# Splitting the first turned chunk of x into two halves at kernel start, so that the first matmul can begin after the first half

A Trainium2 kernel in raw Bass, reviewed for correctness before it was run.

## The reference

~~~python
import jax, jax.numpy as jnp
from jax import lax
import numpy as np
D_MODEL = 2048
BATCH = 1
SEQ = 256
DEPTH = 2
MIX_WIDTH = D_MODEL
HEAD_DIM = 128
ATTN_WIDTH = MIX_WIDTH // 2
N_HEADS = ATTN_WIDTH // HEAD_DIM
POOL_WIDTH = MIX_WIDTH - ATTN_WIDTH
POOL_WINDOWS = (2, 4, 8, 16)
N_POOL_GROUPS = len(POOL_WINDOWS)
POOL_GROUP = POOL_WIDTH // N_POOL_GROUPS
IN_WIDTH = 3 * ATTN_WIDTH + POOL_WIDTH
DILATED_CONFIGS = ((128, 1), (512, 4), (2048, 16))
Q_BLOCK = 64
ROPE_DIM = HEAD_DIM // 4
ROPE_THETA = 500000.0
D_FF = 4 * D_MODEL
EPS = 1e-6
NEG_BIG = -1e30
kernel_name = "hybrid_dilated_attn_multiscale_pool_encoder"
def rms_norm(x, g):
    xf = x.astype(jnp.float32)
    y = xf * lax.rsqrt(jnp.mean(xf * xf, axis=-1, keepdims=True) + EPS)
    return (y * g.astype(jnp.float32)).astype(x.dtype)
def partial_rope(x, positions):
    half = ROPE_DIM // 2
    inv_freq = jnp.power(ROPE_THETA, -jnp.arange(0, ROPE_DIM, 2, dtype=jnp.float32) / ROPE_DIM)
    ang = positions.astype(jnp.float32)[..., None] * inv_freq
    cos = jnp.cos(ang)[:, :, None, :]
    sin = jnp.sin(ang)[:, :, None, :]
    xr = x[..., :ROPE_DIM].astype(jnp.float32)
    x1, x2 = xr[..., :half], xr[..., half:]
    rot = jnp.concatenate([x1 * cos - x2 * sin, x2 * cos + x1 * sin], axis=-1)
    return jnp.concatenate([rot.astype(x.dtype), x[..., ROPE_DIM:]], axis=-1)
def dilated_window_attention(q, k, v, window, dilation):
    B, S, H, Dh = q.shape
    half = window // (2 * dilation)
    L = S // dilation
    nb = -(-L // Q_BLOCK)
    Lp = nb * Q_BLOCK
    kw = Q_BLOCK + 2 * half
    def to_sub(t):
        t = t.reshape(B, L, dilation, H, Dh).transpose(0, 2, 3, 1, 4)
        return jnp.pad(t, ((0, 0), (0, 0), (0, 0), (0, Lp - L), (0, 0)))
    qs, ks, vs = to_sub(q), to_sub(k), to_sub(v)
    qb = qs.reshape(B, dilation, H, nb, Q_BLOCK, Dh) * (Dh ** -0.5)
    pad = ((0, 0), (0, 0), (0, 0), (half, half), (0, 0))
    idx = jnp.arange(nb)[:, None] * Q_BLOCK + jnp.arange(kw)[None, :]
    kb = jnp.take(jnp.pad(ks, pad), idx, axis=3)
    vb = jnp.take(jnp.pad(vs, pad), idx, axis=3)
    s = jnp.einsum('brhnqd,brhnkd->brhnqk', qb, kb).astype(jnp.float32)
    key_pos = idx - half
    q_pos = jnp.arange(nb)[:, None] * Q_BLOCK + jnp.arange(Q_BLOCK)[None, :]
    rel = key_pos[:, None, :] - q_pos[:, :, None]
    valid = (jnp.abs(rel) <= half) & (key_pos[:, None, :] >= 0) & (key_pos[:, None, :] < L)
    s = jnp.where(valid, s, NEG_BIG)
    m = jnp.max(s, axis=-1, keepdims=True)
    p = jnp.exp(s - m)
    den = jnp.sum(p, axis=-1, keepdims=True)
    o = jnp.einsum('brhnqk,brhnkd->brhnqd', p.astype(vb.dtype), vb).astype(jnp.float32) / den
    lse = (m + jnp.log(den))[..., 0]
    o = o.reshape(B, dilation, H, Lp, Dh)[:, :, :, :L].transpose(0, 3, 1, 2, 4).reshape(B, S, H, Dh)
    lse = lse.reshape(B, dilation, H, Lp)[:, :, :, :L].transpose(0, 3, 1, 2).reshape(B, S, H)
    return o, lse
def dilated_mixture_attention(q, k, v):
    outs, lses = [], []
    for window, dilation in DILATED_CONFIGS:
        o, lse = dilated_window_attention(q, k, v, window, dilation)
        outs.append(o)
        lses.append(lse)
    w = jax.nn.softmax(jnp.stack(lses, axis=0), axis=0)
    out = jnp.sum(w[..., None] * jnp.stack(outs, axis=0), axis=0)
    return out.astype(q.dtype)
def multiscale_pool(u, w_pool, pool_scale):
    B, S, _ = u.shape
    uf = u.reshape(B, S, N_POOL_GROUPS, POOL_GROUP).astype(jnp.float32)
    c = jnp.pad(jnp.cumsum(uf, axis=1), ((0, 0), (1, 0), (0, 0), (0, 0)))
    pos = jnp.arange(S)
    outs = []
    for g, win in enumerate(POOL_WINDOWS):
        lo = jnp.clip(pos - win // 2, 0, S)
        hi = jnp.clip(pos + win // 2, 0, S)
        cnt = (hi - lo).astype(jnp.float32)[None, :, None]
        mean = (c[:, hi, g] - c[:, lo, g]) / cnt
        outs.append(mean - uf[:, :, g])
    pooled = jnp.stack(outs, axis=2).astype(u.dtype)
    y = jnp.einsum('bsgc,gcd->bsgd', pooled, w_pool)
    return y.reshape(B, S, POOL_WIDTH) * pool_scale
def hybrid_layer(x, positions, g_mix_pre, w_in, g_attn_out, w_pool, pool_scale, g_pool_out,
                 w_out, g_mix_post, g_ffn_pre, w_up, w_down, g_ffn_post):
    B, S, _ = x.shape
    h = rms_norm(x, g_mix_pre)
    proj = h @ w_in
    q = proj[..., :ATTN_WIDTH].reshape(B, S, N_HEADS, HEAD_DIM)
    k = proj[..., ATTN_WIDTH:2 * ATTN_WIDTH].reshape(B, S, N_HEADS, HEAD_DIM)
    v = proj[..., 2 * ATTN_WIDTH:3 * ATTN_WIDTH].reshape(B, S, N_HEADS, HEAD_DIM)
    u = proj[..., 3 * ATTN_WIDTH:]
    q = partial_rope(q, positions)
    k = partial_rope(k, positions)
    attn = dilated_mixture_attention(q, k, v).reshape(B, S, ATTN_WIDTH)
    pool = multiscale_pool(u, w_pool, pool_scale)
    mixed = jnp.concatenate([rms_norm(attn, g_attn_out), rms_norm(pool, g_pool_out)], axis=-1) @ w_out
    x = x + rms_norm(mixed, g_mix_post)
    f = jnp.square(jax.nn.relu(rms_norm(x, g_ffn_pre) @ w_up)) @ w_down
    return x + rms_norm(f, g_ffn_post)
def setup_inputs(seed: int = 0) -> dict:
    key = jax.random.key(seed)
    ks = jax.random.split(key, 16)
    f32 = jnp.float32
    def gain(k, n):
        return 1.0 + 0.05 * jax.random.normal(k, (DEPTH, n), f32)
    x = jax.random.normal(ks[0], (BATCH, SEQ, D_MODEL), f32)
    positions = jnp.broadcast_to(jnp.arange(SEQ, dtype=jnp.int32), (BATCH, SEQ))
    return {
        "x": x,
        "positions": positions,
        "g_mix_pre": gain(ks[1], D_MODEL),
        "w_in": jax.random.normal(ks[2], (DEPTH, D_MODEL, IN_WIDTH), f32) * D_MODEL ** -0.5,
        "g_attn_out": gain(ks[3], ATTN_WIDTH),
        "w_pool": jax.random.normal(ks[4], (DEPTH, N_POOL_GROUPS, POOL_GROUP, POOL_GROUP), f32) * POOL_GROUP ** -0.5,
        "pool_scale": 1.0 + 0.1 * jax.random.normal(ks[5], (DEPTH, POOL_WIDTH), f32),
        "g_pool_out": gain(ks[6], POOL_WIDTH),
        "w_out": jax.random.normal(ks[7], (DEPTH, MIX_WIDTH, D_MODEL), f32) * MIX_WIDTH ** -0.5,
        "g_mix_post": gain(ks[8], D_MODEL),
        "g_ffn_pre": gain(ks[9], D_MODEL),
        "w_up": jax.random.normal(ks[10], (DEPTH, D_MODEL, D_FF), f32) * D_MODEL ** -0.5,
        "w_down": jax.random.normal(ks[11], (DEPTH, D_FF, D_MODEL), f32) * D_FF ** -0.5,
        "g_ffn_post": gain(ks[12], D_MODEL),
    }
def reference(x, positions, g_mix_pre, w_in, g_attn_out, w_pool, pool_scale, g_pool_out,
              w_out, g_mix_post, g_ffn_pre, w_up, w_down, g_ffn_post):
    for l in range(DEPTH):
        x = hybrid_layer(x, positions, g_mix_pre[l], w_in[l], g_attn_out[l], w_pool[l],
                         pool_scale[l], g_pool_out[l], w_out[l], g_mix_post[l], g_ffn_pre[l],
                         w_up[l], w_down[l], g_ffn_post[l])
    return x
_drawn_inputs = setup_inputs
def setup_inputs(seed=0):
    import zlib
    import numpy as np
    out = dict(_drawn_inputs(seed))
    spreads = {}
    factors = {}
    for name, (base, spread) in spreads.items():
        noise = np.random.default_rng([zlib.crc32(name.encode()), seed]).standard_normal(out[name].shape)
        drawn = base * np.exp(spread * noise) if base else spread * noise
        out[name] = __import__('jax').numpy.asarray(drawn.astype(out[name].dtype))
    for name, factor in factors.items():
        out[name] = (out[name] * factor).astype(out[name].dtype)
    return out
~~~

## The kernel before

This version passed the check below.

Parts that the change does not touch are left out, as marked.

~~~python
import numpy as np
import concourse.bass as bass
from concourse import mybir
F32 = mybir.dt.float32
F32R = mybir.dt.float32r
I32 = mybir.dt.int32
ALU = mybir.AluOpType
ACT = mybir.ActivationFunctionType
AX = mybir.AxisListType
P = 128
D = 2048
SEQ = 256
DEPTH = 2
T = SEQ // P
HALF_W = D // 2
HEADS = HALF_W // 128
WINDOWS = (2, 4, 8, 16)
GROUP = HALF_W // len(WINDOWS)
D_FF = 4 * D
ROPE = 32
THETA = 500000.0
EPS = 1e-6
NEG_BIG = -1e30
CH = 512
KT = D // P
PAIRS = 4
FF_GROUPS = D_FF // D
UNITS_A = 8
CHUNKS = D // CH
HU_B1 = 2 * UNITS_A
HU_B2 = HU_B1 + CHUNKS
HU_F = HU_B2 + CHUNKS
HU_GROUP = 4 * CHUNKS
HU_LAYER = HU_F + FF_GROUPS * HU_GROUP
ACC_B1 = UNITS_A
ACC_B2 = ACC_B1 + CHUNKS
ACC_F = ACC_B2 + CHUNKS
ACC_LAYER = ACC_F + FF_GROUPS * 2 * CHUNKS
TB_QK = 4
TB_H2 = 12
TB_F = 16
TB_LAYER = TB_F + 1
XG_O = 0
XG_LAYER = 4
SQ_B2 = 4
SQ_H2 = 12
SQ_F = 20
SQ_LAYER = 28
RS_X1, RS_P, RS_A, RS_POST1, RS_X2, RS_POST2 = 0, 2, 3, 4, 6, 8
RS_LAYER = 10
COL_X1, COL_P, COL_A, COL_POST1, COL_X2, COL_POST2 = 0, 2, 4, 6, 8, 10
G_MIX, G_FFN, G_ATTN, G_POOL, G_SCALE, G_LAYER = 0, 16, 32, 40, 48, 56
def mix_order(t, c):
    return 4 * (c // 2) + 2 * t + c % 2
def ff_order(t, c):
    return 2 * c + t
def post_order(h, t, c):
    return (mix_order(t, c) - (mix_order(t, c) > 5)) if h else min(ff_order(t, c), 6)
POST_LAYER = 14
POST_SLOT = {(1, 0, 3): 0, (1, 1, 2): 1, (1, 1, 3): 0, (0, 0, 3): 0, (0, 1, 3): 1}
LAST_LAYER = 2
EDGE = max(WINDOWS) // 2
RING = 2 * PAIRS
RAW = PAIRS
XG_SLOTS = 2
T_INIT = POST_LAYER // 2
def trunc_bits(v, bits):
    m, e = np.frexp(v)
    return float(np.ldexp(np.trunc(np.ldexp(m, bits)), int(e) - bits))
def build(nc, x_in, positions, g_mix_pre, w_in, g_attn_out, w_pool, pool_scale, g_pool_out,
          w_out, g_mix_post, g_ffn_pre, w_up, w_down, g_ffn_post, out):
    top = [((nc.sbuf_base + 31) // 32) * 32]
    def region(nbytes):
        at = top[0]
        top[0] += (nbytes + 31) // 32 * 32
        assert top[0] <= nc.sbuf_usable_end, top[0]
        return at
    def at(name, shape, dtype, offset):
        return nc.alloc_sbuf_tensor_at(name, shape, dtype, offset=offset)
    def own(name, shape, dtype=F32):
        return at(name, shape, dtype, region(4 * int(np.prod(shape[1:]))))
    x = own("x", [P, T, D])
    raw = own("raw", [P, RAW, 2 * CH])
# ... lines 84 to 118 left out
    junk = at("junk", [P, CH], F32, r_qkv + 4 * T * CH)
    h_f = at("h_f", [P, T, 4, P], F32, r_qkv + 8 * T * CH)
    act_f = at("act_f", [P, T, CH], F32, r_qkv)
    r_post = region(4 * D)
# ... lines 123 to 133 left out
    gains_half = own("gains_half", [P, 3, DEPTH + 1, KT // 2])
    gain = own("gain", [P, G_LAYER])
    cos_t = own("cos_t", [P, T, ROPE // 2])
    sin_t = own("sin_t", [P, T, ROPE // 2])
    pos_i = own("pos_i", [P, T], I32)
    ss_x = own("ss_x", [P, T, CHUNKS])
    ss_post = own("ss_post", [P, T, CHUNKS])
    mean_sq = own("mean_sq", [P, 12])
    rstd = own("rstd", [P, 12])
    neg_max = own("neg_max", [P, HEADS, T])
    den = own("den", [P, HEADS, T])
    rden = own("rden", [P, HEADS, T])
    minus_half = own("minus_half", [P, 2])
    minus_one = own("minus_one", [P, 1])
    ones = own("ones", [P, 1])
    warm = own("warm", [P, 1])
    rt = [own(f"rt{n}", [P, T, ROPE // 2]) for n in range(6)]
    rt_i = own("rt_i", [P, T, ROPE // 2], I32)
    pos_f = own("pos_f", [P, T])
    freq = own("freq", [P, ROPE // 2])
    acc_pair = [nc.alloc_psum_tensor(f"acc_pair{t}", [P, 2, CH], F32) for t in range(T)]
    acc_bank = [pair[:, 0, :] for pair in acc_pair]
    s_bank = [pair[:, 1, :] for pair in acc_pair]
    t_bank = [nc.alloc_psum_tensor(f"t_bank{n}", [P, CH], F32) for n in range(2)]
    o_bank = nc.alloc_psum_tensor("o_bank", [P, CH], F32)
    ssa_bank = nc.alloc_psum_tensor("ssa_bank", [P, CH], F32)
    sem = nc.alloc_semaphore
    gains_loaded, others_loaded, pos_loaded = (sem("gains_loaded"), sem("others_loaded"),
                                               sem("pos_loaded"))
    ones_made, warm_done = sem("ones_made"), sem("warm_done")
    x_loaded = [sem(f"x_loaded{n}") for n in range(2 * CHUNKS)]
    raw_loaded = [sem(f"raw_loaded{p}") for p in range(RAW)]
    raw_used, h_f_ready = sem("raw_used"), sem("h_f_ready")
    pool_w_loaded = sem("pool_w_loaded")
    post_row_loaded = sem("post_row_loaded")
    stored = sem("stored")
    hi_made, lo_made, w_used = sem("hi_made"), sem("lo_made"), sem("w_used")
    acc_done = sem("acc_done")
    acc_free = [sem(f"acc_free{t}") for t in range(T)]
    tb_done = [sem(f"tb_done{n}") for n in range(2)]
    tb_free = [sem(f"tb_free{n}") for n in range(2)]
    x_ready, xg_ready = sem("x_ready"), sem("xg_ready")
    st_hi, st_lo = sem("st_hi"), sem("st_lo")
    h_hi_made, h_lo_made = sem("h_hi_made"), sem("h_lo_made")
    sq_done, mean_ready, rstd_ready = sem("sq_done"), sem("mean_ready"), sem("rstd_ready")
    x_squared = sem("x_squared")
    post_ready, last_ready = sem("post_ready"), sem("last_ready")
    f_ready, fhi_made, flo_made = sem("f_ready"), sem("fhi_made"), sem("flo_made")
    setup_done, gains_turned, gains_ready, gain_ready = (sem("setup_done"), sem("gains_turned"),
                                                         sem("gains_ready"), sem("gain_ready"))
    ident_made, table_step, count_ready, bias_ready = (sem("ident_made"), sem("table_step"),
                                                      sem("count_ready"), sem("bias_ready"))
    angle_ready, rope_table_ready = sem("angle_ready"), sem("rope_table_ready")
    row_done, row_ready = sem("row_done"), sem("row_ready")
    pooled_made, pooled_hi_made = sem("pooled_made"), sem("pooled_hi_made")
    wp_hi_made = sem("wp_hi_made")
    u_step, pooled_ready, y_done = sem("u_step"), sem("pooled_ready"), sem("y_done")
    y_squared, y_hi_made, y_lo_made = sem("y_squared"), sem("y_hi_made"), sem("y_lo_made")
    y_summed, ssy_done = sem("y_summed"), sem("ssy_done")
    rope_step = sem("rope_step")
    qk_hi_made = sem("qk_hi_made")
    s_done, score_ready, max_ready = sem("s_done"), sem("score_ready"), sem("max_ready")
    exp_done, rden_ready, prob_ready = sem("exp_done"), sem("rden_ready"), sem("prob_ready")
    o_done, o_squared, o_summed = sem("o_done"), sem("o_squared"), sem("o_summed")
    ssa_done = sem("ssa_done")
    def h_cols(t):
        return slice(t * P, (t + 1) * P)
    def c_cols(c):
        return slice(c * CH, (c + 1) * CH)
    def halves(row):
        return row.rearrange("p (a n) -> p a n", a=2)
    def in_turn(row):
        return row.rearrange("p (a n) -> p n a", a=2)
    def put_back(row):
        return row.rearrange("p (n a) -> p a n", a=2)
    ld = bass.ds
    def f_out(dst, u, t):
        return dst[:, ld(u * 4, 4), h_cols(t)]
    def f_part(dst, u, b):
        return dst[:, ld(u * 4 + 2 * b, 2), :]
    def h_pair(l, h, i):
        return 2 * (l * 16 + h * 8 + i)
    def result_stands(eng, t, result, hu):
        if t == 0:
# ... lines 218 to 220 left out
    with nc.Block() as block:
        @block.sync
        def _(sp):
# ... lines 224 to 237 left out
            def load_post_row(g, l):
                src = g[ld(l, 1), :].to_broadcast([P, D])
                sp.dma_start(post_row[:, :], src).then_inc(post_row_loaded, 16)
            def load_group(l, g):
# ... lines 242 to 302 left out
        def _(pe):
            def pair(t, p, hu, half, hi, lo, k0, bank, first, last, result):
# ... lines 305 to 320 left out
                elif end:
                    mm.then_inc(acc_done, 1)
            def unit(hu, result, hi, lo, before=None, tokens_first=False):
                for n in range(4):
                    t, half = (n // 2, n % 2) if tokens_first else (n % 2, n // 2)
                    for p in range(PAIRS):
                        if before is not None:
                            before(n, p)
                        pair(t, p, hu + half, half, hi, lo, 8 * half, acc_bank[t],
                             half == 0, half == 1, result)
            def turned_unit(hu, result, before=None):
                for n in range(4):
                    b, half = n % 2, n // 2
                    if half == 0:
                        pe.wait_ge(acc_free[b], result + 1)
                    for p in range(PAIRS):
                        slot = half * PAIRS + p
                        if before is not None:
                            before(n, p)
                        if b == 0:
# ... lines 341 to 356 left out
            def h_turns(l, h, which):
                for i in which:
                    t, c = i // CHUNKS, i % CHUNKS
                    pe.wait_ge(x_ready, l * 16 + 8 * h + i + 1)
                    if i >= 2:
                        pe.wait_ge(h_lo_made, h_pair(l, h, i - 1))
                    for j in range(4):
                        tr = pe.transpose(t_bank[i % 2][:, h_cols(j)],
                                          x[:, t, c * CH + j * P:c * CH + (j + 1) * P],
                                          ident[:, :])
                    tr.then_inc(tb_done[i % 2], 1)
            def h_first_unit(l, h):
                def before(n, p):
                    if (n, p) == (1, 2):
                        h_turns(l, h, (4, 5))
                    if (n, p) == (2, 1):
                        h_turns(l, h, (6, 7))
                    pe.wait_ge(h_lo_made, h_pair(l, h, 2 * n + p // 2) + p % 2 + 1)
                return before
            pe.sem_inc(w_used, RING)
            for n in range(2):
                pe.sem_inc(acc_free[n], 1)
            def idle_turns(n):
                for j in range(n):
                    pe.transpose(o_bank[:, h_cols(j % 4)], ident[:, :], ident[:, :])
            pe.wait_ge(ident_made, 2)
            idle_turns(10)
            pe.wait_ge(gains_loaded, 16)
            pe.transpose(s_bank[0][:, 0:2 * KT], rows_mix[:, :], ident[0:2 * KT, 0:2 * KT]
                         ).then_inc(gains_turned, 1)
            def x_turn(t, c):
                pe.wait_ge(x_loaded[t * CHUNKS + c], 16)
                if c == 1:
                    pe.wait_ge(h_f_ready, t + 1)
                elif c > 1:
                    pe.wait_ge(h_lo_made, 2 * (2 * (c - 1) + t) + 2)
                for j in range(4):
                    tr = pe.transpose(t_bank[t][:, h_cols(j)],
                                      x[:, t, c * CH + j * P:c * CH + (j + 1) * P], ident[:, :])
                tr.then_inc(tb_done[t], 1)
            def others_turn():
                pe.wait_ge(others_loaded, 16 * 4)
                pe.transpose(ssa_bank[:, 0:5 * KT], rows_others[:, :], ident[0:5 * KT, 0:5 * KT]
                             ).then_inc(gains_turned, 1)
            def first_slot(t, k):
                mm = pe.matmul(acc_bank[t][:, :], h_f[:, t, k, :], in_turn(raw[:, 0, c_cols(k)]),
                               start=k == 0, stop=False)
                if (t, k) == (1, 1):
                    mm.then_inc(raw_used, 1)
            def first_pair(t, s):
                half, p = s // PAIRS, s % PAIRS
                pe.wait_ge(h_lo_made, 2 * (2 * (s // 2) + t) + s % 2 + 1)
                pair(t, p, half, half, h_hi, h_lo, 8 * half, acc_bank[t], False, s == RING - 1, 0)
            x_turn(0, 0)
            idle_turns(6)
            for t in range(T):
                pe.wait_ge(acc_free[t], 1)
            pe.wait_ge(raw_loaded[0], 16)
            pe.wait_ge(h_f_ready, 1)
            first_slot(0, 0)
            x_turn(1, 0)
            first_slot(0, 1)
            pe.wait_ge(h_f_ready, 2)
            first_slot(1, 0)
            first_slot(1, 1)
            pe.sem_inc(w_used, 1)
            x_turn(0, 1)
            first_pair(0, 1)
            x_turn(1, 1)
            first_pair(1, 1)
            for c in range(1, CHUNKS):
                if c == 3:
                    others_turn()
                for t in range(T):
                    first_pair(t, 2 * c)
                    first_pair(t, 2 * c + 1)
                    if c < CHUNKS - 1:
                        x_turn(t, c + 1)
            for l in range(DEPTH):
                hu0 = l * HU_LAYER
                a0 = l * ACC_LAYER
                xg0 = XG_SLOTS + l * XG_LAYER
                if l > 0:
                    unit(hu0, a0, h_hi, h_lo, h_first_unit(l, 0), True)
                def spread_rstd(n, p):
                    if (n, p) == (0, 2):
                        pe.wait_ge(rstd_ready, T + l * RS_LAYER + RS_X1 + T)
                        for t in range(T):
                            mm = pe.matmul(o_bank[:, h_cols(t)],
                                           rstd[:, COL_X1 + t:COL_X1 + t + 1].to_broadcast([P, P]),
                                           ident[:, :], start=True, stop=True)
                        mm.then_inc(row_done, 1)
                turned_unit(hu0 + 2, a0 + 1)
                turned_unit(hu0 + 4, a0 + 2, spread_rstd)
                with pe.Fori(3, 6) as u:
# ... lines 452 to 473 left out
                def turn_qk(c):
                    if c == 0:
                        pe.wait_ge(rope_step, l * 12 + 12)
                    for e in range(2):
# ... lines 478 to 480 left out
                        for n, first_unit in enumerate((2, 4)):
                            for t in range(T):
                                tr = pe.transpose(
                                    t_bank[e][:, n * SEQ + t * P:n * SEQ + (t + 1) * P],
                                    proj[:, first_unit + h // 4, t, h_cols(h % 4)], ident[:, :])
                        tr.then_inc(tb_done[e], 1)
                def scores(c):
                    for e in range(2):
# ... lines 489 to 501 left out
                def turn_probs(c):
                    for e in range(2):
                        pe.wait_ge(prob_ready, l * HEADS + 2 * c + e + 1)
                        pe.wait_ge(tb_free[e], l * 8 + 2 * c + 1)
                        for kt in range(T):
                            for t in range(T):
                                tr = pe.transpose(
                                    t_bank[e][:, kt * SEQ + t * P:kt * SEQ + (t + 1) * P],
                                    probs[:, e, t, :].rearrange("p (n a) -> p a n", a=2)[:, kt, :],
                                    ident[:, :])
                        tr.then_inc(tb_done[e], 1)
                def mix_values(c):
                    if c == 0:
# ... lines 515 to 581 left out
                def turn_f(t):
                    pe.wait_ge(f_ready, l * 32 + t + 1)
                    for j in range(4):
                        tr = pe.transpose(t_bank[t][:, h_cols(j)], act_f[:, t, h_cols(j)],
                                          ident[:, :])
                    tr.then_inc(tb_done[t], 1)
                def group(g, first, last):
                    hu = hu0 + HU_F + g * HU_GROUP
# ... lines 590 to 621 left out
        def _(act):
# ... lines 623 to 627 left out
            def h_hi_pair(bank, g, dst):
                for n in range(2):
                    for j in (2 * n, 2 * n + 1):
                        hi = act.mul(dst[:, j, :], bank[:, h_cols(j)],
                                     gain[:, g + j:g + j + 1])
                    hi.then_inc(h_hi_made, 1)
            def stationary_hi(i, dst, slot, k):
                act.wait_ge(xg_ready, i + 1)
                act.copy(dst, xg[:, slot, :].rearrange("p (k n) -> p k n", k=k)).then_inc(st_hi, 1)
            def h_chunks(l, h, which):
                for i in which:
                    t, c = i // CHUNKS, i % CHUNKS
                    act.wait_ge(tb_done[i % 2], l * TB_LAYER + (0, TB_H2)[h] + i // 2 + 1)
                    h_hi_pair(t_bank[i % 2], (G_MIX, G_FFN)[h] + 4 * c,
                              h_hi[:, 4 * c:4 * c + 4, h_cols(t)])
            def h_squares(l, h, t, which=range(CHUNKS)):
                for c in which:
                    i = t * CHUNKS + c
                    if l or h:
                        act.wait_ge(x_ready, l * 16 + 8 * h + i + 1)
                    else:
                        act.wait_ge(x_loaded[i], 16)
                    if h or i:
                        act.wait_ge(sq_done, l * SQ_LAYER + (0, SQ_H2)[h] + i)
                    act.activation(junk[:, :], x[:, t, c_cols(c)], ACT.Square,
                                   accum_out=ss_x[:, t, c:c + 1]).then_inc(sq_done, 1)
            def activate(l, t):
                result_stands(act, t, l * ACC_LAYER + ACC_F, l * HU_LAYER + HU_F + 1)
                act.activation(halves(act_f[:, t, :]), put_back(acc_bank[t]), ACT.Relu
                               ).then_inc(acc_free[t], 1)
                act.wait_ge(acc_free[t], 1 + l * ACC_LAYER + ACC_F + 1)
                act.activation(act_f[:, t, :], act_f[:, t, :], ACT.Square
                               ).then_inc(f_ready, 1)
            def h_first_unit(l, h, hu):
                split_hi(hu + 1, 1, (1, 2, 3))
                h_chunks(l, h, (4, 5))
                if h:
                    activate(l, 0)
                else:
                    h_squares(l, h, 0, (0, 1))
                h_chunks(l, h, (6, 7))
                if not h:
                    h_squares(l, h, 0, (2, 3))
            def take_proj(l, u, t):
                act.wait_ge(rstd_ready, T + l * RS_LAYER + RS_X1 + t + 1)
                result_stands(act, t, l * ACC_LAYER + u, l * HU_LAYER + u * 2 + 1)
                act.mul(halves(proj_out(u, t)), put_back(acc_bank[t]), rstd[:, COL_X1 + t:COL_X1 + t + 1]
                        ).then_inc(acc_free[t], 1)
            def proj_out(u, t):
                if isinstance(u, int):
                    return proj[:, max(u, 2), t, :]
                return proj[:, ld(u, 1), t, :].rearrange("p a c -> p (a c)")
            def h_first(t):
                act.wait_ge(h_f_ready, t + 1)
                act.copy(h_hi[:, 0:4, h_cols(t)], h_f[:, t, :, :]).then_inc(h_hi_made, 2)
            def h_chunk(t, c):
                act.wait_ge(tb_done[t], c + 1)
                h_hi_pair(t_bank[t], G_MIX + 4 * c, h_hi[:, 4 * c:4 * c + 4, h_cols(t)])
            act.dma_start(rows_mix[:, :], g_mix_pre.rearrange("l (k p) -> (l k) p", p=P)
                          ).then_inc(gains_loaded, 16)
            act.wait_ge(ones_made, 1)
            act.copy(warm[:, :], ones[:, :]).then_inc(warm_done, 1)
            act.sem_inc(hi_made, 1)
            h_first(0)
            split_hi(0, 0, (1,))
            h_first(1)
            split_hi(0, 0, (2,))
            act.wait_ge(gain_ready, 1)
            h_chunk(0, 1)
            split_hi(0, 0, (3,))
            h_chunk(1, 1)
            h_squares(0, 0, 0, (0,))
            split_hi(1, 1, (0,))
            h_squares(0, 0, 0, (1,))
            split_hi(1, 1, (1,))
            h_chunk(0, 2)
            split_hi(1, 1, (2,))
            h_chunk(1, 2)
            split_hi(1, 1, (3,))
            h_squares(0, 0, 0, (2,))
            split_hi(2, 0, (0,))
            h_chunk(0, 3)
            split_hi(2, 0, (1,))
            h_squares(0, 0, 0, (3,))
            h_chunk(1, 3)
            split_hi(2, 0, (2,))
            for l in range(DEPTH):
                hu0 = l * HU_LAYER
                a0 = l * ACC_LAYER
                xg0 = l * XG_LAYER
# ... lines 718 to 754 left out
                def y_parts(g):
# ... lines 756 to 758 left out
                    for m in range(2):
                        col = G_SCALE + 2 * g + m
                        sq = act.activation(y_sq[:, g % 2, m * SEQ:(m + 1) * SEQ],
                                            s_bank[g % 2][:, m * SEQ:(m + 1) * SEQ], ACT.Square,
                                            scale=gain[:, col:col + 1])
                    sq.then_inc(y_squared, 1)
                    for m in range(2):
                        col = G_POOL + 2 * g + m
                        hi = act.mul(f_hi[:, 8 + 2 * g + m, :],
                                     s_bank[g % 2][:, m * SEQ:(m + 1) * SEQ], gain[:, col:col + 1])
                    hi.then_inc(y_hi_made, 1)
                y_parts(0)
# ... lines 771 to 777 left out
                def take_qk(c):
                    for e in range(2):
                        act.wait_ge(tb_done[e], l * TB_LAYER + TB_QK + 2 * c + 1)
                        act.copy(qk_hi[:, e, :], t_bank[e][:, :]).then_inc(qk_hi_made, 1)
                def exponentials(c):
                    for e in range(2):
# ... lines 784 to 796 left out
                def take_probs_t(c):
                    for e in range(2):
                        act.wait_ge(tb_done[e], l * TB_LAYER + TB_QK + 2 * c + 2)
                        act.copy(probs_t[:, e, :, :],
                                 t_bank[e][:, :].rearrange("p (k n) -> p k n", k=2)
                                 ).then_inc(tb_free[e], 1)
                def take_mix(t, c):
# ... lines 804 to 850 left out
                def f_chunk_hi(t):
                    act.wait_ge(tb_done[t], l * TB_LAYER + TB_F + 1)
                    act.copy(f_out(f_hi, 0, t), t_bank[t][:, :].rearrange("p (k n) -> p k n", k=4)
                             ).then_inc(fhi_made, 1)
                def turned_hi(g, u, b):
# ... lines 856 to 864 left out
                def group(g, first, last):
# ... lines 866 to 881 left out
                    if not last:
                        with act.Fori(0, CHUNKS) as c:
                            split_hi(hu + 8 + c * 2 + 2, 0)
                            split_hi(hu + 8 + c * 2 + 3, 1)
                        return
                    r = a0 + ACC_F + g * 8 + CHUNKS
                    with act.Fori(0, CHUNKS - 1) as c:
# ... lines 889 to 910 left out
        def _(dve):
# ... lines 912 to 918 left out
            def scaled(i, slot, bank, g, k):
                dve.wait_ge(st_lo, i + 1)
                dve.tensor_tensor(
                    xg[:, slot, :].rearrange("p (k n) -> p k n", k=k),
                    bank[:, :].rearrange("p (k n) -> p k n", k=k),
                    gain[:, g:g + k, None].to_broadcast([P, k, CH // k]), ALU.mult
                    ).then_inc(xg_ready, 1)
            def mean(col, src):
# ... lines 927 to 952 left out
            def h_chunks(l, h, which):
                for i in which:
                    t, c = i // CHUNKS, i % CHUNKS
                    g = (G_MIX, G_FFN)[h] + 4 * c
                    for n in range(2):
                        dve.wait_ge(h_hi_made, h_pair(l, h, i) + 2)
                        for j in (2 * n, 2 * n + 1):
                            lo = dve.scalar_tensor_tensor(
                                h_lo[:, 4 * c + j, h_cols(t)], t_bank[i % 2][:, h_cols(j)],
                                gain[:, g + j:g + j + 1],
                                h_hi[:, 4 * c + j, h_cols(t)].bitcast(F32),
                                ALU.mult, ALU.subtract)
# ... lines 965 to 973 left out
                    part = x[:, 1, c_cols(c)]
                    dve.scalar_tensor_tensor(xg[:, c % 2, :], part, 1.0, part, ALU.mult, ALU.mult,
                                             accum_out=ss_x[:, 1, c:c + 1]).then_inc(x_squared, 1)
            def mean_x(l, h, t):
                if h or t == 0:
                    dve.wait_ge(sq_done, l * SQ_LAYER + (0, SQ_H2)[h] + 4 + 4 * t)
                else:
                    dve.wait_ge(x_squared, (l + 1) * CHUNKS)
                mean((COL_X1, COL_X2)[h] + t, ss_x[:, t, :])
            def h_first_unit(l, h, hu, late=True):
                if late and h:
                    split_lo(hu + 1, 1, (1,))
                    add_posts(l, h, (4, 5))
                elif late:
                    add_posts(l, h, (4,))
                    split_lo(hu + 1, 1, (1,))
                    h_chunks(l, h, (3,))
                    add_posts(l, h, (5,))
                split_lo(hu + 1, 1, (2, 3))
                if late:
                    add_posts(l, h, (6, 7))
                h_chunks(l, h, range(4, 8))
                if not h:
                    mean_x(l, h, 0)
            dve.sem_inc(lo_made, RAW)
            dve.memset(ones[:, :], 1.0).then_inc(ones_made, 1)
            dve.memset(rstd[:, :], 1.0).then_inc(setup_done, 1)
            dve.memset(gains_d[:, :, DEPTH, :], 0.0).then_inc(setup_done, 1)
            dve.memset(gains_half[:, :, DEPTH, :], 0.0).then_inc(setup_done, 1)
            dve.wait_ge(gains_turned, 1)
            dve.tensor_copy(gain[:, G_MIX:G_MIX + KT], s_bank[0][:, 0:KT]).then_inc(gain_ready, 1)
            dve.tensor_copy(gains_d[:, 0, 0:DEPTH, :],
                            s_bank[0][:, 0:2 * KT].rearrange("p (l k) -> p l k", l=DEPTH)
                            ).then_inc(gains_ready, 1)
            dve.wait_ge(gain_ready, 1)
            def h_first(t):
                dve.wait_ge(tb_done[t], 1)
                dve.tensor_tensor(h_f[:, t, :, :],
                                  t_bank[t][:, :].rearrange("p (k n) -> p k n", k=4),
                                  gain[:, G_MIX:G_MIX + 4, None].to_broadcast([P, 4, P]), ALU.mult
                                  ).then_inc(h_f_ready, 1)
            def h_first_lo(t):
                dve.wait_ge(h_hi_made, 2 * t + 2)
                dve.tensor_tensor(h_lo[:, 0:4, h_cols(t)], h_f[:, t, :, :],
                                  h_hi[:, 0:4, h_cols(t)].bitcast(F32), ALU.subtract
                                  ).then_inc(h_lo_made, 2)
            def h_chunk(t, c):
                for n in range(2):
                    dve.wait_ge(h_hi_made, 2 * (2 * c + t) + 2)
                    for j in (2 * n, 2 * n + 1):
                        g = G_MIX + 4 * c + j
                        lo = dve.scalar_tensor_tensor(
                            h_lo[:, 4 * c + j, h_cols(t)], t_bank[t][:, h_cols(j)],
                            gain[:, g:g + 1], h_hi[:, 4 * c + j, h_cols(t)].bitcast(F32),
                            ALU.mult, ALU.subtract)
                    lo.then_inc(h_lo_made, 1)
            h_first(0)
            dve.sem_inc(lo_made, 1)
            h_first_lo(0)
            h_first(1)
            split_lo(0, 0, (1,))
            h_first_lo(1)
            split_lo(0, 0, (2,))
            h_chunk(0, 1)
            split_lo(0, 0, (3,))
            h_chunk(1, 1)
            squares(0, (0,))
            split_lo(1, 1, (0,))
            squares(0, (1,))
            split_lo(1, 1, (1,))
            h_chunk(0, 2)
            split_lo(1, 1, (2,))
            h_chunk(1, 2)
# ... lines 1047 to 1059 left out
            def other_gains():
                dve.wait_ge(gains_turned, 2)
                half = KT // 2
                for at_col, n, src in ((G_FFN, KT, 0), (G_ATTN, half, 2 * KT)):
                    dve.tensor_copy(gain[:, at_col:at_col + n], ssa_bank[:, src:src + n]
                                    ).then_inc(gain_ready, 1)
                dve.tensor_copy(gains_d[:, 1, 0:DEPTH, :],
                                ssa_bank[:, 0:2 * KT].rearrange("p (l k) -> p l k", l=DEPTH)
                                ).then_inc(gains_ready, 1)
                def half_rows(n):
                    return ssa_bank[:, (2 + n) * KT:(3 + n) * KT].rearrange("p (l k) -> p l k", l=DEPTH)
                for n in (0, 2):
                    dve.tensor_copy(gains_half[:, n, 0:DEPTH, :], half_rows(n)).then_inc(gains_ready, 1)
# ... lines 1073 to 1075 left out
                dve.wait_ge(gains_ready, 5)
                dve.tensor_copy(gain[:, G_POOL:G_LAYER].rearrange("p (y k) -> p y k", y=2),
                                gains_half[:, 1:3, 0, :]).then_inc(gain_ready, 1)
                dve.wait_ge(gain_ready, 4)
                dve.wait_ge(setup_done, 3)
            for l in range(DEPTH):
# ... lines 1082 to 1111 left out
                def pool_rows(g):
# ... lines 1113 to 1116 left out
                    u_do(dve.tensor_tensor(inner, inner,
                                           rstd_row[:, None, :].to_broadcast([P, 2, SEQ]), ALU.mult))
                    lo, hi, now = 0, wide_row, u
                    for n in range(g + 1):
# ... lines 1121 to 1127 left out
                    u_do(dve.tensor_tensor(part, now[:, :, EDGE:EDGE + SEQ],
                                           over_count[:, g, None, :].to_broadcast([P, 2, SEQ]),
                                           ALU.mult))
                    dve.tensor_tensor(
# ... lines 1132 to 1166 left out
                for t in range(T):
                    dve.wait_ge(acc_free[t], 1 + a0 + 6)
                    qk = proj[:, 2:6, t, :].rearrange("p u (h d) -> p u h d", d=P)
                    x1, x2 = qk[:, :, :, 0:hr], qk[:, :, :, hr:ROPE]
                    cs = cos_t[:, t, None, None, :].to_broadcast([P, 4, 4, hr])
                    sn = sin_t[:, t, None, None, :].to_broadcast([P, 4, 4, hr])
                    step = l * 12 + t * 6
                    if t:
# ... lines 1175 to 1183 left out
                def y_rest(g):
                    dve.wait_ge(y_hi_made, l * 4 + g + 1)
                    for m in range(2):
                        col = G_POOL + 2 * g + m
                        lo = dve.scalar_tensor_tensor(
                            f_lo[:, 8 + 2 * g + m, :], s_bank[g % 2][:, m * SEQ:(m + 1) * SEQ],
                            gain[:, col:col + 1], f_hi[:, 8 + 2 * g + m, :].bitcast(F32),
                            ALU.mult, ALU.subtract)
                    lo.then_inc(y_lo_made, 1)
# ... lines 1193 to 1207 left out
                def qk_rest(c):
                    for e in range(2):
                        dve.wait_ge(qk_hi_made, l * HEADS + 2 * c + e + 1)
                        dve.tensor_tensor(qk_lo[:, e, :], t_bank[e][:, :],
                                          qk_hi[:, e, :].bitcast(F32), ALU.subtract
                                          ).then_inc(tb_free[e], 1)
                def masked_scores(c):
                    for e in range(2):
                        h = 2 * c + e
                        dve.wait_ge(s_done, l * HEADS + h + 1)
                        if c > 0:
                            dve.wait_ge(tb_done[e], l * TB_LAYER + TB_QK + 2 * c)
                        dve.scalar_tensor_tensor(
                            probs[:, e].rearrange("p t n -> p (t n)"), s_bank[e][:, :],
# ... lines 1222 to 1226 left out
                def normalised(c):
                    for e in range(2):
# ... lines 1229 to 1232 left out
                        dve.tensor_scalar(probs[:, e, 0, :], probs[:, e, 0, :], rden[:, h, 0:1],
                                          None, ALU.mult)
                        dve.tensor_scalar(probs[:, e, 1, :], probs[:, e, 1, :], rden[:, h, 1:2],
                                          None, ALU.mult).then_inc(prob_ready, 1)
                split_lo(hu0 + 16, 0)
                qk_rest(0)
# ... lines 1239 to 1296 left out
                def f_chunk_lo(t):
                    dve.wait_ge(fhi_made, l * 32 + t + 1)
                    dve.tensor_tensor(f_out(f_lo, 0, t),
                                      t_bank[t][:, :].rearrange("p (k n) -> p k n", k=4),
                                      f_out(f_hi, 0, t).bitcast(F32), ALU.subtract
                                      ).then_inc(flo_made, 1)
# ... lines 1303 to 1319 left out
                def down_sum(g, c, t, first):
# ... lines 1321 to 1324 left out
                    if first:
                        dve.tensor_scalar(dst, put_back(acc_bank[t]), over_mean, None, ALU.mult
                                          ).then_inc(acc_free[t], 1)
                    else:
                        dve.scalar_tensor_tensor(dst, put_back(acc_bank[t]), over_mean, dst,
                                                 ALU.mult, ALU.add).then_inc(acc_free[t], 1)
                def group(g, first, last):
# ... lines 1332 to 1362 left out
                    if not last:
                        return
                    c = CHUNKS - 1
                    for src, at_col in ((gains_d, G_MIX), (gains_half, G_ATTN)):
                        n = src.shape[1] * src.shape[3]
                        dve.tensor_copy(gain[:, at_col:at_col + n],
                                        src[:, :, ld(l + 1, 1), :].rearrange("p y a k -> p (y a) k")
                                        ).then_inc(gain_ready, 1)
# ... lines 1371 to 1392 left out
        def _(pool):
# ... lines 1394 to 1430 left out
            def rope_tables():
# ... lines 1432 to 1440 left out
                for t in range(T):
                    step(pool.tensor_scalar(rt[2][:, t, :], freq[:, :], pos_f[:, t:t + 1], None,
                                            ALU.mult))
                step(pool.memset(turns, 0.0))
# ... lines 1445 to 1542 left out
_INS = ("x", "positions", "g_mix_pre", "w_in", "g_attn_out", "w_pool", "pool_scale", "g_pool_out",
        "w_out", "g_mix_post", "g_ffn_pre", "w_up", "w_down", "g_ffn_post")
def kernel(**inputs):
# ... lines 1546 to 1549 left out
    for name in _INS:
        a = np.ascontiguousarray(inputs[name])
        arrays[f"in_{name}"] = a
        args.append(nc.dram_tensor(f"in_{name}", a.shape, mybir.dt.from_np(a.dtype),
                                   kind="ExternalInput").ap())
    out = nc.dram_tensor("out", (1, SEQ, D), F32, kind="ExternalOutput").ap()
# ... lines 1556 to 1559 left out
~~~

## The change

At kernel start the tensor engine turns the first chunk of x into `t_bank[0]`, the vector engine scales it into `h_f`, and the first matmul waits for all of it. The change cuts that step in two for token tile 0. The second of the four transposes raises `half_turned`, the vector engine scales columns 0 to 255 and raises `h_f_half`, and `first_slot(0, 0)` waits only for that. The second half follows under `tb_done[0]` and raises `h_f_ready` as before, which shortens the chain to the first matmul.

~~~diff
--- before.py
+++ after.py
@@ -169,8 +169,9 @@
     stored = sem("stored")
     hi_made, lo_made, w_used = sem("hi_made"), sem("lo_made"), sem("w_used")
     acc_done = sem("acc_done")
     acc_free = [sem(f"acc_free{t}") for t in range(T)]
+    half_turned, h_f_half = sem("half_turned"), sem("h_f_half")
     tb_done = [sem(f"tb_done{n}") for n in range(2)]
     tb_free = [sem(f"tb_free{n}") for n in range(2)]
     x_ready, xg_ready = sem("x_ready"), sem("xg_ready")
     st_hi, st_lo = sem("st_hi"), sem("st_lo")
@@ -392,8 +393,10 @@
                     pe.wait_ge(h_lo_made, 2 * (2 * (c - 1) + t) + 2)
                 for j in range(4):
                     tr = pe.transpose(t_bank[t][:, h_cols(j)],
                                       x[:, t, c * CH + j * P:c * CH + (j + 1) * P], ident[:, :])
+                    if (t, c, j) == (0, 0, 1):
+                        tr.then_inc(half_turned, 1)
                 tr.then_inc(tb_done[t], 1)
             def others_turn():
                 pe.wait_ge(others_loaded, 16 * 4)
                 pe.transpose(ssa_bank[:, 0:5 * KT], rows_others[:, :], ident[0:5 * KT, 0:5 * KT]
@@ -411,9 +414,9 @@
             idle_turns(6)
             for t in range(T):
                 pe.wait_ge(acc_free[t], 1)
             pe.wait_ge(raw_loaded[0], 16)
-            pe.wait_ge(h_f_ready, 1)
+            pe.wait_ge(h_f_half, 1)
             first_slot(0, 0)
             x_turn(1, 0)
             first_slot(0, 1)
             pe.wait_ge(h_f_ready, 2)
@@ -677,8 +680,10 @@
                 if isinstance(u, int):
                     return proj[:, max(u, 2), t, :]
                 return proj[:, ld(u, 1), t, :].rearrange("p a c -> p (a c)")
             def h_first(t):
+                if t == 0:
+                    act.wait_ge(h_f_half, 1)
                 act.wait_ge(h_f_ready, t + 1)
                 act.copy(h_hi[:, 0:4, h_cols(t)], h_f[:, t, :, :]).then_inc(h_hi_made, 2)
             def h_chunk(t, c):
                 act.wait_ge(tb_done[t], c + 1)
@@ -1006,8 +1011,20 @@
                             s_bank[0][:, 0:2 * KT].rearrange("p (l k) -> p l k", l=DEPTH)
                             ).then_inc(gains_ready, 1)
             dve.wait_ge(gain_ready, 1)
             def h_first(t):
+                if t == 0:
+                    dve.wait_ge(half_turned, 1)
+                    dve.tensor_tensor(h_f[:, 0, 0:2, :],
+                                      t_bank[0][:, 0:2 * P].rearrange("p (k n) -> p k n", k=2),
+                                      gain[:, G_MIX:G_MIX + 2, None].to_broadcast([P, 2, P]),
+                                      ALU.mult).then_inc(h_f_half, 1)
+                    dve.wait_ge(tb_done[0], 1)
+                    dve.tensor_tensor(h_f[:, 0, 2:4, :],
+                                      t_bank[0][:, 2 * P:4 * P].rearrange("p (k n) -> p k n", k=2),
+                                      gain[:, G_MIX + 2:G_MIX + 4, None].to_broadcast([P, 2, P]),
+                                      ALU.mult).then_inc(h_f_ready, 1)
+                    return
                 dve.wait_ge(tb_done[t], 1)
                 dve.tensor_tensor(h_f[:, t, :, :],
                                   t_bank[t][:, :].rearrange("p (k n) -> p k n", k=4),
                                   gain[:, G_MIX:G_MIX + 4, None].to_broadcast([P, 4, P]), ALU.mult
~~~

## The check

The check is the build for the chip, then a run in the instruction-level simulator with its race detector on. The run must end, and the outputs must be finite and agree with the reference within bounds. The ways it can end:

A. it passes
B. a data race: two accesses to the same memory (SBUF, PSUM or DRAM) that nothing orders, a PSUM bank conflict among them
C. a semaphore race: a wait that different increments can meet, or an increment or clear that is not ordered with a wait and can change what the wait sees
D. deadlock or hang: instructions wait on each other for ever, whether the build finds the cycle, the simulator stops, or the run times out
E. NaN or inf turns up in an output or on the way
F. wrong values: finite, but they differ from the reference by more than the check allows
G. a read of memory that was never written or still holds another tile's data, or an access out of bounds
H. the build refuses the kernel: no space, an operand or instruction that the hardware rules do not allow, or a check of the builder such as low-precision accumulation
I. the chip stops the program with an error

## The review, before the run

**Semaphore counts.** `x_turn(0, 0)` is called once, so `(t, c, j) == (0, 0, 1)` raises `half_turned` to 1 exactly once, and the only wait is for 1. `h_f_half` is also raised once and waited for at 1 by PE and ACT. `h_f_ready` still receives one increment for t = 0, now from the second half, and one for t = 1. The waits `h_f_ready, t + 1` and `h_f_ready, 2` therefore keep their meaning. `tb_done[0]` is untouched. No wait can be met by a wrong increment.

**Deadlock.** DVE needs `half_turned`, then `tb_done[0]`, both from `x_turn(0, 0)`. That call needs only x and what already stood before it. PE then waits for `h_f_half`, which DVE raises without needing anything later from PE. There is no cycle.

**`h_f`.** `first_slot(0, 0)` and `first_slot(0, 1)` read `h_f[:, 0, 0, :]` and `h_f[:, 0, 1, :]`. Both lie in the slice `0:2` covered by `h_f_half`. The second DVE instruction writes `2:4`, which is disjoint. ACT's `h_first(0)` waits for both `h_f_half` and `h_f_ready`. `h_first_lo(0)` waits for `h_hi_made`, which follows ACT's copy. Safe.

**Reuse of `t_bank[0]`.** `x_turn(0, 1)` waits for `h_f_ready` at 1, and PE has by then also waited for `h_f_half`. Both DVE reads precede the overwrite. Safe.

**Shapes and numerics.** `[P, 2, 128]` against `gain[:, G_MIX:G_MIX + 2, None]` broadcast matches, and the second half uses `G_MIX + 2` with columns 256 to 511. There is one PSUM input and one SBUF input, and the products are the same as before. Each PE transpose writes whole columns and nothing accumulates, so the values at the intended addresses are right.

**`t_bank[0]` between the halves.** This place deserves the least trust. `t_bank` is `[P, CH]` in fp32: 512 × 4 = 2048 bytes, exactly one PSUM bank on all 128 partitions. The four transposes write columns 0–127, 128–255, 256–383 and 384–511 of that same bank. DVE is released by `dve.wait_ge(half_turned, 1)`, after the second transpose, and reads `t_bank[0][:, 0:2 * P]`. PE goes straight on to j = 2 and j = 3 with no wait.

Nothing orders those two PE writes against the first DVE read, since `tb_done[0]` is waited for only after that read is issued. The bytes are disjoint, but the bank and all four quadrants are the same. The Trainium skill's PSUM page says two engines on one bank and quadrant at once collide even at disjoint columns, and tells the author to guard by bank, not by address.

The overlap is likely, not only possible. If the gains are already in place, DVE is parked on `half_turned` while two transposes remain. The DVE instruction needs at least 256 cycles at 0.96 GHz, about 270 ns plus its fixed cost. If DVE is late with the gain copies, the order is still left to chance.

The surrounding code keeps the whole-bank discipline. In `h_chunk` DVE waits for `h_hi_made` at `+ 2` before both halves, so it never reads the bank while ACT still does. In `x_turn` the increment of `tb_done` used to come only after the fourth transpose. The change breaks that rule for this bank.

The check includes a race detector, so this should be reported as an unordered PSUM bank access near the start, before any comparison of outputs. It would pass only if the detector compared byte ranges alone.

Chances: A 11%, B 83%, C 1%, D 1%, E 0.5%, F 1%, G 1%, H 1%, I 0.5%.

Forecast: B

## The result

The version failed with a data race.

~~~text
PsumBankConflict: PSUM bank conflict (core 0): DVE READ(t_bank0) and the earlier PE WRITE(t_bank0) both use PSUM bank 4, partitions 0-31, and nothing orders them: the earlier instruction is PE instruction #15 and engine DVE is only synchronized with PE instructions through #13. Two engines may not access one 2048-byte PSUM bank within the same 32-partition quadrant at the same time, reads included and whether or not their bytes overlap (here partitions 0-127 on PE and 0-127 on DVE): the bank is one single-ported RAM per partition and the hardware does not arbitrate. On trn2 the NEFF runs to completion and NRT reports TRAINIUM_NC_ERROR_TYPE_PSUM_COLLISION (NRT_EXEC_COMPLETED_WITH_ERR, code 1004), a colliding read can return corrupted data and a colliding Activation or DVE write is mostly dropped; measured for every pairing of a PE write, an Activation read or write and a DVE read or write in one block, clean across quadrants and across banks. Order the two with a semaphore wait, or put them on different banks. (neuron-cc's scheduler fences such pairs, in a pass concourse does not run; Tile serializes the accesses to each PSUM bank.)
Prior Instruction I-1409 :  PE Matmult out=[dt.float32@t_bank0_set+384:[[512, 128], [1, 128]]] in=[dt.float32@ident_87_set:[[128, 128], [1, 128]], dt.float32@x_49_set+384:[[4096, 128], [1, 128]]] start_tensor_calc=True stop_tensor_calc=True is_transpose=True tile_size=(128, 128) tile_position=(0, 0)  update:S[tb_done0]++1
Current Instruction I-10269 : DVE TensorTensor wait:S[half_turned]>=1 out=[dt.float32@h_f_81_set:[[1024, 128], [1, 256]]] in=[dt.float32@t_bank0_set:[[512, 128], [1, 256]], dt.float32@gain_94_set:[[56, 128], [1, 2], [0, 128]]] op=AluOpType.mult  update:S[h_f_half]++1
~~~

## The repair

A later version passed the same check. Against the failing version:

~~~diff
--- before.py
+++ after.py
@@ -164,19 +164,19 @@
     x_loaded = [sem(f"x_loaded{n}") for n in range(2 * CHUNKS)]
     raw_loaded = [sem(f"raw_loaded{p}") for p in range(RAW)]
     raw_used, h_f_ready = sem("raw_used"), sem("h_f_ready")
     pool_w_loaded = sem("pool_w_loaded")
     post_row_loaded = sem("post_row_loaded")
     stored = sem("stored")
     hi_made, lo_made, w_used = sem("hi_made"), sem("lo_made"), sem("w_used")
     acc_done = sem("acc_done")
     acc_free = [sem(f"acc_free{t}") for t in range(T)]
-    half_turned, h_f_half = sem("half_turned"), sem("h_f_half")
+    h_f_half = sem("h_f_half")
     tb_done = [sem(f"tb_done{n}") for n in range(2)]
     tb_free = [sem(f"tb_free{n}") for n in range(2)]
     x_ready, xg_ready = sem("x_ready"), sem("xg_ready")
     st_hi, st_lo = sem("st_hi"), sem("st_lo")
     h_hi_made, h_lo_made = sem("h_hi_made"), sem("h_lo_made")
     sq_done, mean_ready, rstd_ready = sem("sq_done"), sem("mean_ready"), sem("rstd_ready")
     x_squared = sem("x_squared")
     post_ready, last_ready = sem("post_ready"), sem("last_ready")
     f_ready, fhi_made, flo_made = sem("f_ready"), sem("fhi_made"), sem("flo_made")
@@ -388,20 +388,18 @@
             def x_turn(t, c):
                 pe.wait_ge(x_loaded[t * CHUNKS + c], 16)
                 if c == 1:
                     pe.wait_ge(h_f_ready, t + 1)
                 elif c > 1:
                     pe.wait_ge(h_lo_made, 2 * (2 * (c - 1) + t) + 2)
                 for j in range(4):
                     tr = pe.transpose(t_bank[t][:, h_cols(j)],
                                       x[:, t, c * CH + j * P:c * CH + (j + 1) * P], ident[:, :])
-                    if (t, c, j) == (0, 0, 1):
-                        tr.then_inc(half_turned, 1)
                 tr.then_inc(tb_done[t], 1)
             def others_turn():
                 pe.wait_ge(others_loaded, 16 * 4)
                 pe.transpose(ssa_bank[:, 0:5 * KT], rows_others[:, :], ident[0:5 * KT, 0:5 * KT]
                              ).then_inc(gains_turned, 1)
             def first_slot(t, k):
                 mm = pe.matmul(acc_bank[t][:, :], h_f[:, t, k, :], in_turn(raw[:, 0, c_cols(k)]),
                                start=k == 0, stop=False)
                 if (t, k) == (1, 1):
@@ -1007,24 +1005,23 @@
             dve.memset(gains_half[:, :, DEPTH, :], 0.0).then_inc(setup_done, 1)
             dve.wait_ge(gains_turned, 1)
             dve.tensor_copy(gain[:, G_MIX:G_MIX + KT], s_bank[0][:, 0:KT]).then_inc(gain_ready, 1)
             dve.tensor_copy(gains_d[:, 0, 0:DEPTH, :],
                             s_bank[0][:, 0:2 * KT].rearrange("p (l k) -> p l k", l=DEPTH)
                             ).then_inc(gains_ready, 1)
             dve.wait_ge(gain_ready, 1)
             def h_first(t):
                 if t == 0:
-                    dve.wait_ge(half_turned, 1)
+                    dve.wait_ge(tb_done[0], 1)
                     dve.tensor_tensor(h_f[:, 0, 0:2, :],
                                       t_bank[0][:, 0:2 * P].rearrange("p (k n) -> p k n", k=2),
                                       gain[:, G_MIX:G_MIX + 2, None].to_broadcast([P, 2, P]),
                                       ALU.mult).then_inc(h_f_half, 1)
-                    dve.wait_ge(tb_done[0], 1)
                     dve.tensor_tensor(h_f[:, 0, 2:4, :],
                                       t_bank[0][:, 2 * P:4 * P].rearrange("p (k n) -> p k n", k=2),
                                       gain[:, G_MIX + 2:G_MIX + 4, None].to_broadcast([P, 2, P]),
                                       ALU.mult).then_inc(h_f_ready, 1)
                     return
                 dve.wait_ge(tb_done[t], 1)
                 dve.tensor_tensor(h_f[:, t, :, :],
                                   t_bank[t][:, :].rearrange("p (k n) -> p k n", k=4),
                                   gain[:, G_MIX:G_MIX + 4, None].to_broadcast([P, 4, P]), ALU.mult
~~~

## Which parts matter

Each of these was run through the same check:

- only the part of the repair at lines 397 to 398 (from `if (t, c, j) == (0, 0, 1):`) of the failing version: deadlocked ("DeadlockException: Deadlock detected! / simulate(): machine quiescent with 43 timeline(s) still parked — deadlock: /   core 0 I-10269: parked on SemWait { wait: SyncWait { sync_type: semaphore, id: 128, ant_name: Some("half_turned"), wait_mode: sem_ge_imm, wait_value: Some(1), wait_reg: None }, receive_overhead_ns: 7 }")
- only the part of the repair at lines 1016 to 1016 (from `dve.wait_ge(half_turned, 1)`) of the failing version: passed the check
- only the part of the repair at lines 1021 to 1021 (from `dve.wait_ge(tb_done[0], 1)`) of the failing version: failed with a data race, as before

## Why

**The fault.** The change adds an early signal in `x_turn(0, 0)`: `if (t, c, j) == (0, 0, 1): tr.then_inc(half_turned, 1)`. In `h_first(0)`, `dve.wait_ge(half_turned, 1)` then releases the read of `t_bank[0][:, 0:2 * P]`. At that moment PE still has j = 2 and j = 3 to write, with no wait in between.

`t_bank[0]` is `[P, CH]` in fp32, so 512 × 4 = 2048 bytes, which is one whole PSUM bank. Transposes 2 and 3 write columns 256–511 and the DVE instruction reads columns 0–255. The bytes differ, but the bank and the quadrants are the same. `half_turned` covers only the first two transposes, and `tb_done[0]` is waited for after the read has been issued.

**The message.** It can be matched to the code without guessing. The PE write goes to `t_bank0_set+384`, reads `x_49_set+384` and updates `tb_done0`. With t = 0 and c = 0, 384 = 3 × 128, so this is j = 3, the fourth transpose. The DVE instruction waits for `half_turned` and updates `h_f_half`.

DVE is "only synchronized with PE instructions through #13" and the writer is #15. If #13 is j = 1, which carries the increment, then j = 2 is #14 and j = 3 is #15. Counting from one, ten idle transposes, the gains transpose and j = 0 come before j = 1, and this gives 13 as well. Bank 4 also fits: the two `acc_pair` tensors of 4096 bytes per partition fill banks 0 to 3.

**What the repair does.** The curing line is the first wait in `h_first(0)`, changed to `dve.wait_ge(tb_done[0], 1)`. That increment sits on the fourth transpose, so every write of the turn is ordered before either DVE read. The run with this line alone passed. It is a real cure: the accesses are now ordered, and no check is bypassed.

The other lines are cleanup:

- Removing only the second `dve.wait_ge(tb_done[0], 1)` failed with a data race, as before. Once the first wait names `tb_done[0]`, the second adds nothing.
- Removing only the `half_turned` increment deadlocked. The waiter is DVE, at the first statement of `h_first(0)`. The increment it needs stood in PE's `x_turn(0, 0)`, and with that line gone nothing raises the semaphore. PE comes later, after `idle_turns(6)`, to `pe.wait_ge(h_f_half, 1)`, which only DVE's next instruction would raise.
- Dropping the declaration of `half_turned` follows once nothing uses it. That part was not run alone.

The repaired code keeps `h_f_half`. PE may still start `first_slot(0, 0)` after half of the scaling, but the scaling can no longer overlap the four transposes of `x_turn(0, 0)`.

**Not settled.** The message shows missing order, not that the two accesses coincided in time. It names j = 3 only; j = 2 is equally unordered by the code, but no report names it. The time saved by either form is not shown. Placing the two halves in different banks, one of the two remedies the message offers, was not run.

## On a chip

Yes, whenever the accesses overlap in time: the Trainium skill's PSUM page says a TensorE write and a VectorE read in one bank and quadrant raise `PSUM_COLLISION` (status 1004) even at disjoint columns, and that colliding reads mostly return wrong data. Here that could corrupt values in the first half of `h_f` for token tile 0, which feeds the first matmuls. This rests on that page and the tool message; no chip run of this kernel is shown.

## The review in hindsight

The review was right in letter, cause and place. The deciding step was to size the buffer before looking at the slices: "512 × 4 = 2048 bytes, exactly one PSUM bank on all 128 partitions". It then followed PE past the new increment: "PE goes straight on to j = 2 and j = 3 with no wait". Having found the columns disjoint, it did not stop there, because it applied the bank rule instead of the byte rule.

One sentence is loose: "In `x_turn` the increment of `tb_done` used to come only after the fourth transpose." It still does. What changed is that DVE no longer waits for it before its first read. The claim that the overlap is "likely, not only possible" rests on an estimate of the DVE read and on gains already in place; it gives no time for the two remaining transposes, and no run shown measures the overlap. The forecast did not need it, since the message rests on missing order.

## What to carry to other kernels

When a change signals a consumer partway through a series of writes to one PSUM tile, work out the tile's bank and check every write that remains after the signal. Disjoint columns are not enough: two engines in one 2 KiB bank and one 32-partition quadrant must be ordered, or the pieces placed in different banks. When a semaphore is retired, change the wait together with the increment: here, dropping only the increment deadlocked.
